# A change to a kernel

A Trainium2 kernel in raw Bass. Each change is traced through the code before it is run; then its result is given, and at the end why.

## The inputs

From the reference program:

~~~python
D_MODEL = 1024
BATCH = 1
SEQ = 1024
DEPTH = 2
HEAD_DIM = 64
BRANCH_WIDTH = D_MODEL
A_Q_HEADS = BRANCH_WIDTH // HEAD_DIM
A_KV_HEADS = 2
A_WINDOW = 128
B_Q_HEADS = BRANCH_WIDTH // HEAD_DIM
B_KV_HEADS = 4
B_PAIRS = ((128, 1), (512, 4), (2048, 16))
N_GROUPS = len(B_PAIRS)
BLOCK = 128
ROT_DIM = HEAD_DIM // 4
ROPE_THETA = 500000.0
EPS = 1e-6
N_MIXERS = 2
N_A = (DEPTH + 1) // 2
N_B = DEPTH // 2
A_COLS = (A_Q_HEADS + 2 * A_KV_HEADS) * HEAD_DIM + BRANCH_WIDTH
B_GROUP_COLS = (B_Q_HEADS + 2 * B_KV_HEADS) * HEAD_DIM
B_COLS = N_GROUPS * B_GROUP_COLS + BRANCH_WIDTH
SCALE = HEAD_DIM ** -0.5
GRID_W = 64
CTX_LEN = 256
N_HEADS = 8
KV_HEADS = 2
GROUP = N_HEADS // KV_HEADS
HEAD_DIM_2 = D_MODEL // N_HEADS
Q_DIM = N_HEADS * HEAD_DIM_2
KV_DIM = KV_HEADS * HEAD_DIM_2
AXIS_DIM = HEAD_DIM_2 // 2
AXIS_PAIRS = AXIS_DIM // 2
ROPE_THETA_2 = 10000.0
Q_BLOCK = 128
ATTN_SCALE = 1.0 / math.sqrt(HEAD_DIM_2)
POOL_WINDOWS = (2, 4, 8, 16)
D_FF = 2816
CONV_W = 3
def setup_inputs(seed=0):
    out = dict(first_inputs(seed))
    for name, value in second_inputs(seed + 1).items():
        if name != "x":
            out[name + "_2"] = value
    return out
def setup_inputs(seed=0):
    import zlib
    import numpy as np
    out = dict(_drawn_inputs(seed))
    spreads = {}
    factors = {'norm_a': 8.0,
     'q_gain_a': 8.0,
     'k_gain_a': 8.0,
     'sinks_a': 8.0,
     'norm_b': 8.0,
     'q_gain_b': 8.0,
     'k_gain_b': 8.0,
     'g_pre_mix_2': 30.28,
     'g_post_ffn_2': 23.6,
     'g_q_2': 64.0,
     'g_k_2': 64.0,
     'b_pool_2': 200.0,
     'pool_scale_2': 200.0,
     'conv_b_2': 200.0,
     'c_2': 2.736,
     'ctx_2': 8.0,
     'c_ctx_2': 8.0,
     'b_mod_2': 8.0,
     'g_post_mix_2': 50.023,
     'g_pre_ffn_2': 8.0,
     'w_qkv_2': 8.0,
     'w_o_2': 8.0,
     'w_pool_2': 8.0,
     'w_up_2': 2.721,
     'conv_w_2': 2.99,
     'w_down_2': 2.721}
    for name, (base, spread) in spreads.items():
        noise = np.random.default_rng([zlib.crc32(name.encode()), seed]).standard_normal(out[name].shape)
        drawn = base * np.exp(spread * noise) if base else spread * noise
        out[name] = __import__('jax').numpy.asarray(drawn.astype(out[name].dtype))
    for name, factor in factors.items():
        out[name] = (out[name] * factor).astype(out[name].dtype)
    return out
~~~

## The kernel

This version passes the check below. Parts that the changes do not touch are left out, as marked.

~~~python
from contextlib import ExitStack
import numpy as np
import concourse.bass as bass
from concourse import mybir
F32 = mybir.dt.float32
F32R = mybir.dt.float32r
ALU = mybir.AluOpType
ACT = mybir.ActivationFunctionType
AX_X = mybir.AxisListType.X
P = 128
D = 1024
KT = D // P
TILES = 8
# ... lines 14 to 25 left out
CTX_TILES = 2
ALL_TILES = CTX_TILES + TILES
FT = 2816 // P
DFF = 2816
class Count:
    def __init__(self, nc, ctx, name):
        self.sem, self.base = ctx.enter_context(nc.semaphore(name)), 0
    def at(self, n):
        return self.base + n
    def passed(self, n):
        self.base += n
# ... lines 37 to 39 left out
        self.raw0 = Count(nc, ctx, "raw0")
        self.raw1 = Count(nc, ctx, "raw1")
        self.raw2 = Count(nc, ctx, "raw2")
        self.raw3 = Count(nc, ctx, "raw3")
        self.split = Count(nc, ctx, "split")
        self.split_used = Count(nc, ctx, "split_used")
        self.high = Count(nc, ctx, "high")
        self.acc = Count(nc, ctx, "acc")
        self.acc_used_dve = Count(nc, ctx, "acc_used_dve")
        self.acc_used_act = Count(nc, ctx, "acc_used_act")
        self.sq = Count(nc, ctx, "sq")
        self.sums = Count(nc, ctx, "sums")
        self.rstd = Count(nc, ctx, "rstd")
        self.staged = Count(nc, ctx, "staged")
# ... lines 54 to 57 left out
        self.lo_done = Count(nc, ctx, "lo_done")
# ... lines 59 to 86 left out
        self.up_hi = Count(nc, ctx, "up_hi")
        self.up_lo = Count(nc, ctx, "up_lo")
# ... lines 89 to 102 left out
        self.loads = Count(nc, ctx, "loads")
    def sb(self, stack, name, shape, dt=F32):
        self.n += 1
        return stack.enter_context(self.nc.sbuf_tensor(f"{name}_{self.n}", shape, dt))
def bcast(ap, n):
    return ap.unsqueeze(2).broadcast_to([ap.shape[0], ap.shape[1], n])
class Weights:
    RING = 4
    HALVES = 2
    def __init__(self, core, st, w, chunk0=0):
        self.core, self.w, self.chunk0, self.cw = core, w, chunk0, w.shape[3]
        self.raw = core.sb(st, "w_raw", [P, self.HALVES, KT // self.HALVES, self.cw])
        self.hi = core.sb(st, "w_hi", [P, self.RING, self.cw], F32R)
        self.lo = core.sb(st, "w_lo", [P, self.RING, self.cw], F32R)
    def load(self, sp, c, h):
        KH = KT // self.HALVES
        sp.dma_start(self.raw[:, h], self.w[self.chunk0 + c, :, h * KH:(h + 1) * KH, :])\
          .then_inc((self.core.raw0, self.core.raw1)[h].sem, 16)
    def split(self, pool, c, k):
        core, KH = self.core, KT // self.HALVES
# ... lines 123 to 129 left out
        pool.nop(nofuse=True)
        pool.tensor_tensor(self.lo[:, s], self.raw[:, h, k % KH], self.hi[:, s].bitcast(F32), ALU.subtract)\
            .then_inc(core.split.sem, 1)
    def first_loads(self, sp):
        for h in range(self.HALVES):
            self.load(sp, 0, h)
    def split_one(self, pool, k):
        core = self.core
        pool.wait_ge(core.raw0.sem, core.raw0.at(16))
        pool.nop(nofuse=True)
        raw, hi, lo = (x.rearrange("p o n -> p (o n)") for x in
                       (self.raw[:, 0, bass.ds(k, 1)], self.hi[:, bass.ds(k, 1)], self.lo[:, bass.ds(k, 1)]))
        pool.tensor_copy(hi, raw).then_inc(core.high.sem, 1)
        pool.wait_ge(core.high.sem, core.high.at(k + 1))
        pool.nop(nofuse=True)
        pool.tensor_tensor(lo, raw, hi.bitcast(F32), ALU.subtract).then_inc(core.split.sem, 1)
    def first_splits(self, pool, done=0):
        for k in range(done, self.RING):
            self.split(pool, 0, k)
def project(core, T, tokens_of, mtiles, weights, chunks, dest, add=False, side=None, store=None):
    nc, (t_hi, t_lo) = core.nc, T
    RING, HALVES = weights.RING, weights.HALVES
# ... lines 152 to 160 left out
    cw, w_hi, w_lo = weights.cw, weights.hi, weights.lo
    with ExitStack() as st:
        if side:
            side.buffers(st)
        with nc.Block() as block:
            @block.sync
            def _(sp):
                if side:
                    side.sync(sp, 0)
                def stores(c):
                    for m in range(mtiles):
                        used, each = (core.acc_used_dve, even) if m % 2 == 0 else (core.acc_used_act, odd)
# ... lines 173 to 187 left out
            def _(pool):
                def splits(c, first):
                    for k in range(first, KT):
                        if k == RING - 1:
                            pool.wait_ge(core.acc.sem, core.acc.at(c * mtiles + 1))
                        else:
                            done = k + 1 if k < RING - 1 else k
# ... lines 195 to 200 left out
            def _(pe):
                pe.nop().then_inc(core.split_used.sem, RING - 1)
                pe.nop().then_inc(core.acc.sem, 1)
                def products(c):
                    for k in range(KT):
                        pe.wait_ge(core.split.sem, core.split.at(c * KT + k + 1))
                        for m in range(mtiles):
                            if k == 0:
                                used, n = ((core.acc_used_dve, m) if add else
                                           ((core.acc_used_dve, core.acc_used_act)[m % 2], m // 2))
                                each = even if (add or m % 2 == 0) else odd
# ... lines 212 to 273 left out
class Stage:
    def __init__(self, core, source):
        self.core, self.source = core, source
    def buffers(self, st, tiles):
        core = self.core
        self.tiles = tiles
# ... lines 280 to 287 left out
        core = self.core
# ... lines 289 to 293 left out
        core, ss, rs = self.core, self.ss[:, s:s + 1], self.rs[:, s:s + 1]
        pool.wait_ge(core.sq.sem, core.sq.at(m + 1))
        pool.nop(nofuse=True)
        pool.wait_ge(core.staged.sem, core.staged.at(m + 1))
        pool.nop(nofuse=True)
        pool.tensor_scalar(rs, ss, 1.0 / D, EPS, ALU.mult, ALU.add).then_inc(core.links_pool.sem, 1)
        pool.wait_ge(core.links_pool.sem, core.links_pool.at(m + 1))
        pool.nop(nofuse=True)
# ... lines 302 to 305 left out
        core = self.core
# ... lines 307 to 310 left out
    def passed(self):
        core = self.core
# ... lines 313 to 319 stand in the diff
        rows = core.sb(st, "rows", [P, 2, D])
        tmp = core.sb(st, "columns", [P, 2, KT, P])
        stage.buffers(st, tiles)
        with nc.Block() as block:
# ... lines 324 to 358 left out
            def _(dve):
                dve.nop().then_inc(core.turned_used.sem, 4)
                dve.nop().then_inc(core.staged.sem, 2)
                with dve.Fori(0, pairs) as i:
# ... lines 363 to 378 left out
                    for s in range(2):
                        m = 2 * i + s
                        dve.wait_ge(core.hi_done.sem, core.hi_done.at(m + 1))
                        if plain is None:
                            cols = bass.ds(m * P, P)
                            dve.tensor_tensor(T[1][:, :, cols], tmp[:, s], T[0][:, :, cols].bitcast(F32), ALU.subtract)\
                               .then_inc(core.lo_done.sem, 1)
                            dve.wait_ge(core.lo_done.sem, core.lo_done.at(m + 1))
            @block.tensor
            def _(pe):
                with pe.Fori(0, pairs) as i:
                    for s in range(2):
                        m = 2 * i + s
                        pe.wait_ge(core.staged.sem, core.staged.at(m + 3))
                        for b in range(2):
                            pe.wait_ge(core.turned_used.sem, core.turned_used.at(2 * m + b + 1))
                            for k in range(4):
                                last = nc.tensor.transpose(core.ps[:, 2 * s + b, k * P:(k + 1) * P],
                                                           rows[:, s, (4 * b + k) * P:(4 * b + k + 1) * P], core.ident[:])
                            last.then_inc(core.turned.sem, 1)
            @block.sync
# ... lines 400 to 406 stand in the diff
    core.turned_used.passed(2 * tiles + 4)
    core.hi_done.passed(tiles)
    if shift is not None:
        core.shifted.passed(tiles)
    if plain is None:
        core.lo_done.passed(tiles)
class Merged(Stage):
    def __init__(self, core, u, gate):
        self.core, self.u, self.gate, self.ng = core, u, gate, len(u)
    def buffers(self, st, tiles):
        core, ng = self.core, self.ng
        self.tiles = tiles
# ... lines 419 to 427 left out
        core = self.core
# ... lines 429 to 438 left out
        sem, n = (self.core.ready0, self.core.ready1)[s], 16 * (self.ng + 1)
        eng.wait_ge(sem.sem, sem.at(n * i + n))
    def act(self, act, i, s, m):
        core = self.core
# ... lines 443 to 451 left out
    def rows(self, s, g):
        return self.U[:, s, g, :, 0:QUAD * HD].rearrange("p u (h d) -> p u h d", d=HD)
    def factor(self, s, g):
        return self.w[:, s, g].unsqueeze(3).broadcast_to([P, UNITS, QUAD, HD])
    def pool(self, pool, i, s, m):
        core = self.core
# ... lines 458 to 467 left out
        core, ng = self.core, self.ng
# ... lines 469 to 490 left out
        core, w, ng = self.core, self.w[:, s], self.ng
# ... lines 492 to 508 left out
    def passed(self):
        core, n, ng = self.core, self.tiles, self.ng
        for c, k in ((core.ready0, 8 * (ng + 1)), (core.ready1, 8 * (ng + 1)), (core.stage_act, 1),
                     (core.sums, 1), (core.links_dve, 7 if ng > 1 else 1)):
            c.passed(k * n)
        if ng > 1:
            for c, k in ((core.mins, 1), (core.expo, 1), (core.hidden, 2 * (ng - 1)), (core.least, 1), (core.stage_pool, ng - 1)):
                c.passed(k * n)
class Rows(Stage):
    def buffers(self, st, tiles):
        self.tiles = tiles
# ... lines 520 to 527 left out
    def passed(self):
        pass
def heads(core, tiles, rows, nh, hd, gain, rotated=None):
    nc, pairs = core.nc, tiles // 2
    with ExitStack() as st:
        sq = core.sb(st, "head_squares", [P, 2, nh * hd])
# ... lines 534 to 540 left out
            def _(act):
                with act.Fori(0, pairs) as i:
                    for s in range(2):
                        m = 2 * i + s
                        act.wait_ge(core.staged.sem, core.staged.at(m + 1))
                        act.activation(sq[:, s], rows(m), ACT.Square).then_inc(core.sq.sem, 1)
# ... lines 547 to 605 left out
UNITS = QH // QUAD
UCOLS = (QUAD + 2) * HD
UOUT = QUAD * HD + 2 * QUAD
class Group:
    def __init__(self, dilation, first, prev, gain, rotary, masks, result, sink=None):
        self.tokens_of, self.prev = tokens_by(dilation), prev
        self.gain, self.rotary, self.masks, self.sink = gain, rotary, masks, sink
        view = {1: "u (t r) n -> u t r n", 4: "u (b r c) n -> u c b r n", 16: "u (r c) n -> u c r n"}[dilation]
        sizes = {1: {"r": P}, 4: {"b": 2, "c": 4}, 16: {"c": TILES}}[dilation]
        self.dilation, self.result = dilation, result.rearrange(view, **sizes)
        self.first = first
# ... lines 617 to 620 left out
def mixer(core, T, w, groups):
# ... lines 622 to 626 left out
    QK = (QUAD + 1) * HD
    sinks = groups[0].sink is not None
    stored = (core.stored0, core.stored1, core.stored2, core.stored3)
    with ExitStack() as st:
        raw = core.sb(st, "w_raw", [P, KT, UCOLS])
        w_hi = core.sb(st, "w_hi", [P, 2, KT, UCOLS], F32R)
        w_lo = core.sb(st, "w_lo", [P, 2, KT, UCOLS], F32R)
        z = core.sb(st, "z", [P, 4, UCOLS])
        sq = core.sb(st, "squares", [P, QK])
# ... lines 636 to 656 left out
        class At:
            def __init__(self, i, t, group, unit):
                self.i, self.t, self.g, self.unit = i, t, group, unit
                self.par, self.q = t % 2, t % 4
                self.prev = group.prev(t) if group else False
                self.slots = (0, 1) if self.prev else (self.par,)
        def walk(eng, step):
# ... lines 664 to 666 left out
                    def at(stage, t=t, i=i):
                        lag = LAG[stage]
                        if isinstance(i, int) and not 0 <= i - lag < ITEMS:
                            return None
                        group = cur if t >= lag else before
                        if group is None:
                            return None
                        return At(i - lag, (t - lag) % TILES, group, u if t >= lag else u - 1)
                    step(eng, at, t, i, u, more)
            before = None
            for n, group in enumerate(groups):
                first = n * UNITS
# ... lines 679 to 691 left out
        with nc.Block() as block:
            @block.sync
            def _(sp):
                KH = KT // 2
                def load(u, h):
                    sp.dma_start(raw[:, h * KH:(h + 1) * KH], w[u, :, h * KH:(h + 1) * KH]).then_inc((core.raw0, core.raw1)[h].sem, 16)
# ... lines 698 to 715 left out
                sp.wait_ge(core.split.sem, core.split.at(KH))
                load(1, 0)
                walk(sp, step)
                for s in stored:
                    sp.wait_ge(s.sem, s.at(16 * ITEMS // 4 + 16))
            @block.gpsimd
            def _(pool):
                def split(u, k):
                    pool.tensor_copy(weights(w_hi, u, k), raw[:, k]).then_inc(core.high.sem, 1)
                    pool.wait_ge(core.high.sem, core.high.at(u * KT + k + 1))
                    pool.nop(nofuse=True)
                    pool.tensor_tensor(weights(w_lo, u, k), raw[:, k], weights(w_hi, u, k).bitcast(F32), ALU.subtract)\
                        .then_inc(core.split.sem, 1)
                def step(pool, at, t, i, u, more):
                    if more:
                        if t % (KT // 2) == 0:
                            half = (core.raw0, core.raw1)[t // (KT // 2)]
                            pool.wait_ge(half.sem, half.at(u * 16 + 32))
                            pool.nop(nofuse=True)
                        if t == 0 and not (isinstance(u, int) and u == 0):
                            pool.wait_ge(core.acc.sem, core.acc.at(i))
# ... lines 737 to 739 left out
                    if a:
# ... lines 741 to 749 left out
                        pool.tensor_tensor(zz[:, :, 0], by_cos[:, :, 0], by_sin[:, :, 1], ALU.subtract).then_inc(core.rot_pool.sem, 1)
# ... lines 751 to 759 left out
                    a = at("split")
                    if a:
                        pool.wait_ge(core.acc_used_act.sem, core.acc_used_act.at(a.i + 2))
                        if not (isinstance(a.i, int) and a.i < TILES):
# ... lines 764 to 773 stand in the diff
                def project_part(a, t, ks):
                    for k in ks:
                        if t == 0:
                            pe.wait_ge(core.split.sem, core.split.at(a.i + k + 1))
                        if k == 0:
                            pe.wait_ge(core.acc_used_act.sem, core.acc_used_act.at(a.i + 1))
                        hi, lo = a.g.tokens_of(t_hi, k, t), a.g.tokens_of(t_lo, k, t)
# ... lines 781 to 783 left out
                    if ks[-1] == KT - 1:
                        last.then_inc(core.acc.sem, 1)
# ... lines 786 to 835 left out
            @block.scalar
# ... lines 837 to 842 stand in the diff
                        act.wait_ge(core.kq_turned.sem, core.kq_turned.at(2 * a.i + 1))
                        act.activation(qT[:], qbank, ACT.Copy).then_inc(core.kq_out_act.sem, 1)
                    a = at("square")
                    if a:
                        act.wait_ge(core.acc_used_act.sem, core.acc_used_act.at(a.i + 2))
                        if not (isinstance(a.i, int) and a.i < 1):
                            act.wait_ge(core.sums.sem, core.sums.at(a.i))
                        act.activation(sq[:], z[:, a.q, 0:QK], ACT.Square).then_inc(core.sq.sem, 1)
# ... lines 851 to 874 left out
                    if a:
# ... lines 876 to 879 left out
                        act.activation(dst, src, ACT.Copy).then_inc(core.probs_t_act.sem, 1)
                    a = at("project")
                    if a:
                        act.wait_ge(core.acc.sem, core.acc.at(a.i + 1))
# ... lines 884 to 886 left out
                        act.activation(z[:, a.q], zbank, ACT.Copy).then_inc(core.acc_used_act.sem, 1)
                walk(act, step)
            @block.vector
            def _(dve):
# ... lines 891 to 893 left out
                dve.nop().then_inc(core.probs_t.sem, 4)
# ... lines 895 to 900 stand in the diff
                        dve.wait_ge(core.scores.sem, core.scores.at(a.i + 1))
# ... lines 902 to 904 left out
                        dve.nop(nofuse=True)
# ... lines 906 to 940 left out
                    if a:
# ... lines 942 to 944 left out
                        dve.tensor_tensor(k_hl[:, a.par, 1], z[:, a.q, QUAD * HD:QK].unsqueeze(1).broadcast_to([P, 2, HD]),
                                          k_hl[:, a.par, 0], ALU.subtract).then_inc(core.kq_rows.sem, 1)
# ... lines 947 to 954 left out
                    if a:
# ... lines 956 to 959 left out
                        dve.wait_ge(core.pv.sem, core.pv.at(a.i + 1 + 2))
                        dve.tensor_copy(U[:, a.q, 0:QUAD * HD], o_bank).then_inc(core.heads_out.sem, 1)
                walk(dve, step)
    n = ITEMS
    for c, each, more in ((core.split, 1, 0), (core.high, 1, 0), (core.acc, 1, 0), (core.acc_used_act, 1, 1), (core.sq, 1, 0),
                          (core.sums, 1, 0), (core.rstd, 1, 0), (core.rot_dve, 1, 0), (core.links_dve, 1, 0),
                          (core.staged, 2, 0), (core.links_pool, 2, 0), (core.rot_pool, 2, 0), (core.kq_hi, 2, 0),
                          (core.kq_rows, 2, 0), (core.kq_turned, 2, 0), (core.kq_out_act, 1, 0), (core.kq_out_dve, 1, 0),
                          (core.values, 1, 0), (core.scores, 1, 0), (core.least, 4, 4), (core.probs, 4, 0),
                          (core.probs_t, 2, 4), (core.probs_t_dve, 1, 1), (core.probs_t_act, 1, 1), (core.pv, 1, 2),
                          (core.heads_out, 1, 1), (core.stored0, 4, 16), (core.stored1, 4, 16), (core.stored2, 4, 16),
                          (core.stored3, 4, 16), (core.raw0, 2, 0), (core.raw1, 2, 0)):
        c.passed(each * n + more)
# ... lines 973 to 975 left out
def turn_keys(core, rows, kT_hi, kT_lo):
    nc = core.nc
# ... lines 978 to 991 stand in the diff
                    for s in range(2):
                        m = 2 * i + s
                        pe.wait_ge(core.staged.sem, core.staged.at(m + 1))
                        pe.wait_ge(core.lo_done.sem, core.lo_done.at(m + 1))
                        for g in range(KV2):
                            last = nc.tensor.transpose(core.ps[:, s, g * P:(g + 1) * P],
                                                       staged[:, s, g * HD2:(g + 1) * HD2], core.ident[:])
                        last.then_inc(core.turned.sem, 1)
# ... lines 1000 to 1005 stand in the diff
                        act.activation(kT_hi[:, :, bass.ds(m * P, P)],
                                       core.ps[:, s, 0:KV2 * P].rearrange("p (g t) -> p g t", t=P), ACT.Copy)\
                           .then_inc(core.hi_done.sem, 1)
            @block.vector
            def _(dve):
                dve.nop().then_inc(core.lo_done.sem, 2)
                with dve.Fori(0, ALL_TILES // 2) as i:
                    for s in range(2):
                        m = 2 * i + s
                        dve.wait_ge(core.hi_done.sem, core.hi_done.at(m + 1))
                        cols = bass.ds(m * P, P)
                        dve.tensor_tensor(kT_lo[:, :, cols], core.ps[:, s, 0:KV2 * P].rearrange("p (g t) -> p g t", t=P),
                                          kT_hi[:, :, cols].bitcast(F32), ALU.subtract).then_inc(core.lo_done.sem, 1)
# ... lines 1019 to 1022 left out
def latent_attention(core, q, kT_hi, kT_lo, v):
    nc = core.nc
    KEYS = ALL_TILES * P
    SCALE = 1.0 / float(np.sqrt(HD2))
    GROUPS = [range(0, 4), range(4, 8), range(8, 10)]
    PARTS = [(0, 512), (512, 1024), (1024, KEYS)]
# ... lines 1029 to 1114 left out
            def _(pool):
                pool.tensor_copy(qs[:].rearrange("p h d -> p (h d)"), q(0)).then_inc(core.kq_rows.sem, 1)
                with pool.Fori(1, TILES) as t:
                    pool.wait_ge(core.kq_turned.sem, core.kq_turned.at(2 * t))
                    pool.nop(nofuse=True)
                    pool.tensor_copy(qs[:].rearrange("p h d -> p (h d)"), q(t)).then_inc(core.kq_rows.sem, 1)
# ... lines 1121 to 1189 left out
    for c, total_count in ((core.kq_rows, TILES), (core.kq_turned, 2 * TILES), (core.kq_hi, 2 * TILES),
                           (core.kq_out_dve, 2 * TILES), (core.scores, n), (core.least, n), (core.mins, n),
# ... lines 1192 to 1204 stand in the diff
        cv = core.sb(st, "convolved", [P, TOK])
        ex = core.sb(st, "hidden", [P, TOK])
        g_hi = core.sb(st, "hidden_hi", [P, 2, TOK], F32R)
        g_lo = core.sb(st, "hidden_lo", [P, 2, TOK], F32R)
        raws = (core.raw0, core.raw1)
        downs = (core.raw2, core.raw3)
        def steps(eng, step):
            step(eng, 0, 0, first=True)
            with eng.Fori(0, (FT - 2) // 2) as i:
                step(eng, 2 * i + 1, 1)
                step(eng, 2 * i + 2, 0)
            step(eng, FT - 1, 1, last=True)
        with nc.Block() as block:
# ... lines 1218 to 1227 stand in the diff
                        sp.wait_ge(core.up_lo.sem, core.up_lo.at(f - 1))
                        sp.wait_ge(core.down_lo.sem, core.down_lo.at(f - 1))
                        load(f, s)
            @block.gpsimd
            def _(pool):
                def up(f, s):
                    pool.wait_ge(core.up_hi.sem, core.up_hi.at(f + 1))
                    pool.nop(nofuse=True)
                    pool.tensor_tensor(up_lo[:, s], up_raw[:, s], up_hi[:, s].bitcast(F32), ALU.subtract)\
                        .then_inc(core.up_lo.sem, 1)
                def down(f, s):
                    pool.wait_ge(core.down_hi.sem, core.down_hi.at(f + 1))
                    pool.nop(nofuse=True)
                    pool.tensor_tensor(down_lo[:, s], down_raw[:, s], down_hi[:, s].bitcast(F32), ALU.subtract)\
                        .then_inc(core.down_lo.sem, 1)
                def step(pool, f, s, first=False, last=False):
# ... lines 1244 to 1250 stand in the diff
                def up(f, s, first=False):
                    act.wait_ge(raws[s].sem, raws[s].at(8 * (f - s) + 16))
                    if not first:
                        act.wait_ge(core.val.sem, core.val.at(f - 1))
                    act.activation(up_hi[:, s], up_raw[:, s], ACT.Copy).then_inc(core.up_hi.sem, 1)
                def step(act, f, s, first=False, last=False):
                    if not last:
                        up(f + 1, 1 - s, first=first)
                    act.wait_ge(downs[s].sem, downs[s].at(8 * (f - s) + 16))
                    act.wait_ge(core.out_done.sem, core.out_done.at(16 * f + 16))
                    act.activation(down_hi[:, s], down_raw[:, s], ACT.Copy).then_inc(core.down_hi.sem, 1)
                    act.wait_ge(core.gate.sem, core.gate.at(f + 1))
                    act.wait_ge(core.val_used.sem, core.val_used.at(f + 1))
                    act.activation(cv[:], core.ps[:, 0:2, :].rearrange("p b n -> p (b n)"), ACT.Identity,
                                   scale=conv[:, 1, bass.ds(f, 1)], bias=conv[:, 3, bass.ds(f, 1)]).then_inc(core.gate_mid.sem, 1)
                    act.wait_ge(core.gate_used.sem, core.gate_used.at(2 * f + 3))
                    act.wait_ge(core.g_lo.sem, core.g_lo.at(f + 1))
# ... lines 1268 to 1274 stand in the diff
                dve.nop().then_inc(core.val_used.sem, 1)
# ... lines 1276 to 1307 left out
            def _(pe):
                pe.nop().then_inc(core.out_done.sem, 32)
                def up(f, s):
# ... lines 1311 to 1334 left out
                def step(pe, f, s, first=False, last=False):
                    up(f, s)
                    if not first:
                        down(f - 1, 1 - s)
# ... lines 1339 to 1344 stand in the diff
              core.gate_mid, core.expo, core.g_hi):
        c.passed(FT)
    core.gate_used.passed(2 * FT + 1)
    core.val_used.passed(FT + 1)
    core.g_lo.passed(FT + 1)
# ... lines 1350 to 1356 stand in the diff
        ss = core.sb(st, "sum_sq", [P, TILES])
        rs = core.sb(st, "rstd", [P, TILES])
        prev = core.sb(st, "old_rows", [P, 2, D]) if old is not None else None
        with nc.Block() as block:
            @block.scalar
            def _(act):
                for m in range(TILES):
                    if m >= 2:
                        act.wait_ge(core.sq.sem, core.sq.at(m - 1))
                    act.activation(junk[:, m % 2], y(m), ACT.Square, accum_out=ss[:, m:m + 1]).then_inc(core.sq.sem, 1)
            @block.gpsimd
            def _(pool):
                for m in range(TILES):
                    pool.wait_ge(core.sq.sem, core.sq.at(m + 1))
# ... lines 1371 to 1378 left out
            def _(dve):
                for m in range(TILES):
# ... lines 1381 to 1384 left out
                    if old is None:
                        dve.tensor_tensor(x(m), x(m), y(m), ALU.add).then_inc(core.staged.sem, 1)
                    else:
# ... lines 1388 to 1400 stand in the diff
    core.links_dve.passed(TILES)
    core.staged.passed(TILES)
    if old is not None:
        core.ready0.passed(16 * TILES // 2)
        core.ready1.passed(16 * TILES // 2)
def copies(core, pairs):
    with core.nc.Block() as block:
        @block.sync
        def _(sp):
            for dst, src in pairs:
                sp.dma_start(dst, src).then_inc(core.loads.sem, 16)
            sp.wait_ge(core.loads.sem, core.loads.at(16 * len(pairs)))
    core.loads.passed(16 * len(pairs))
def turn_vectors(core, packed, cols):
    nc, n = core.nc, packed.shape[0] // P
    with ExitStack() as st:
        rows = core.sb(st, "vector_rows", [P, n, P])
        with nc.Block() as block:
            @block.sync
            def _(sp):
                sp.dma_start(rows[:], packed.rearrange("(n p) c -> p n c", p=P)).then_inc(core.loads.sem, 16)
            @block.tensor
            def _(pe):
                pe.wait_ge(core.loads.sem, core.loads.at(16))
                for i in range(n):
                    last = nc.tensor.transpose(core.ps[:, 0, i * P:(i + 1) * P], rows[:, i], core.ident[:])
                last.then_inc(core.turned.sem, 1)
            @block.vector
            def _(dve):
                dve.wait_ge(core.turned.sem, core.turned.at(1))
                dve.tensor_copy(cols[:], core.ps[:, 0, 0:n * P]).then_inc(core.links_dve.sem, 1)
# ... lines 1432 to 1437 left out
        def _(act):
            act.activation(out, c, ACT.Silu)
class Modulation:
    CW = 512
    def __init__(self, core, vectors, w, chunk0, chunks, outs, shifts):
        self.core, self.vectors, self.w, self.chunk0, self.chunks = core, vectors, w, chunk0, chunks
        self.outs, self.shifts, self.nv, self.half = outs, shifts, len(vectors), chunks // 2
        assert self.half % 2 == 0
    def buffers(self, st):
        self.raw = self.core.sb(st, "mod_weights", [P, 2, KT, self.CW])
        self.sums = self.core.sb(st, "mod_sums", [P, self.chunks, self.nv, self.CW])
    def sync(self, sp, c):
        core = self.core
# ... lines 1451 to 1457 left out
        core, nv, links = self.core, self.nv, self.core.links_dve
# ... lines 1459 to 1472 left out
        core, nc = self.core, self.core.nc
# ... lines 1474 to 1482 left out
        core = self.core
# ... lines 1484 to 1488 left out
    def passed(self):
        core, n = self.core, self.chunks
        for c, count in ((core.ready0, 8 * n), (core.ready1, 8 * n), (core.up_used, n + 2), (core.turned, 1),
                         (core.links_dve, self.nv * KT * n)):
            c.passed(count)
# ... lines 1494 to 1496 left out
        def _(dve):
            dve.tensor_scalar(out, scale, 1.0, None, ALU.add).then_inc(core.links_dve.sem, 1)
            dve.wait_ge(core.links_dve.sem, core.links_dve.at(1))
            dve.tensor_tensor(out, out, gain, ALU.mult).then_inc(core.links_dve.sem, 1)
    core.links_dve.passed(2)
def rows_of_product(core, a, b, out):
    nc = core.nc
    with ExitStack() as st:
        ab = core.sb(st, "product", [P, KT])
        diag = core.sb(st, "diagonals", [P, KT, P])
        with nc.Block() as block:
            @block.vector
            def _(dve):
                dve.tensor_tensor(ab[:], a, b, ALU.mult).then_inc(core.links_dve.sem, 1)
                dve.wait_ge(core.links_dve.sem, core.links_dve.at(1))
                for k in range(KT):
                    dve.tensor_scalar(diag[:, k], core.ident[:], ab[:, k:k + 1], None, ALU.mult).then_inc(core.staged.sem, 1)
                dve.wait_ge(core.turned.sem, core.turned.at(1))
                dve.tensor_copy(out, core.ps[:, 0:2, :].rearrange("p b n -> p (b n)")).then_inc(core.links_dve.sem, 1)
            @block.tensor
            def _(pe):
                pe.wait_ge(core.staged.sem, core.staged.at(KT))
                for k in range(KT):
                    last = nc.tensor.matmul(core.ps[:, k // 4, (k % 4) * P:(k % 4 + 1) * P], core.ones[:], diag[:, k],
                                            start=True, stop=True)
                last.then_inc(core.turned.sem, 1)
    core.links_dve.passed(2)
    core.staged.passed(KT)
    core.turned.passed(1)
def pool_windows(core, h, inv_count):
    nc, TOK, PAD = core.nc, TILES * P, 8
# ... lines 1528 to 1533 stand in the diff
            @block.sync
            def _(sp):
                sp.dma_start(inv[:], inv_count.rearrange("g n -> (g n)").partition_broadcast(P).rearrange("p (g n) -> p g n", n=TOK))\
                  .then_inc(core.loads.sem, 16)
            def program(eng, e):
                links = engines[e]
                done = [0]
                def link(ins):
                    done[0] += 1
                    ins.then_inc(links.sem, 1)
                    eng.wait_ge(links.sem, links.at(done[0]))
# ... lines 1545 to 1553 stand in the diff
                    step, at, n = 1, 0, TOK + 2 * PAD
                    while step < SIZES[g]:
# ... lines 1556 to 1566 left out
            def _(dve):
                counts[0] = program(dve, 0)
            @block.gpsimd
            def _(pool):
                counts[1] = program(pool, 1)
# ... lines 1572 to 1617 left out
def build(nc, I, out, stop=None):
    with ExitStack() as ctx:
        core = Core(nc, ctx)
        core.ps = ctx.enter_context(nc.psum_tensor("ps", [P, 8, 512], F32))
        core.ident = core.sb(ctx, "identity", [P, P])
        core.ones = core.sb(ctx, "ones", [P, P])
        core.minus_half = core.sb(ctx, "minus_half", [P, 32])
        vec = core.sb(ctx, "vectors", [P, VECTOR_ROWS])
        nsink = core.sb(ctx, "minus_sinks", [P, QH])
        mod = [core.sb(ctx, f"modulation{i}", [P, 48]) for i in range(2)]
        mod_ctx = core.sb(ctx, "modulation_ctx", [P, 48])
        sc = core.sb(ctx, "silu_c", [P, 2, KT])
        pre = core.sb(ctx, "pre_gain", [P, KT])
        X = core.sb(ctx, "x", [P, TILES, D])
        def vcol(name, i=0, n=8):
            return vec[:, VECTORS[name] + 8 * i:VECTORS[name] + 8 * i + n]
        def x_tile(m):
# ... lines 1635 to 1637 left out
        x_dram = nc.dram_tensor("x_kept", (P, TILES, D), F32, kind="Internal").ap()
        def ended():
            with nc.Block() as block:
                @block.sync
                def _(sp):
                    for m in range(TILES):
                        sp.dma_start(out[0, m * P:(m + 1) * P, :], X[:, m]).then_inc(core.loads.sem, 16)
                    sp.wait_ge(core.loads.sem, core.loads.at(16 * TILES))
        with nc.Block() as block:
            @block.vector
            def _(dve):
                dve.memset(core.ones[:], 1.0)
                dve.memset(core.minus_half[:], -0.5)
# ... lines 1651 to 1655 left out
            def _(dve):
                dve.tensor_scalar(nsink[:], nsink[:], -1.0, None, ALU.mult)
                dve.tensor_copy(sc[:, 0], vcol("c"))
                dve.tensor_copy(sc[:, 1], vcol("c_ctx"))
# ... lines 1660 to 1663 left out
        def group(st, n, first, dilation, prev, gain_dram, masks, sink=None):
# ... lines 1665 to 1668 left out
                def _(dve):
                    dve.tensor_scalar(gain[:, 0], gain[:, 0], -HD ** -0.5, None, ALU.mult)
# ... lines 1671 to 1682 left out
        def mixer_out(ng, w_out, side):
            with ExitStack() as st:
                T = split_columns(st)
# ... lines 1686 to 1691 left out
        with ExitStack() as st:
            T = split_columns(st)
# ... lines 1694 to 1698 left out
        with ExitStack() as st:
            T = split_columns(st)
# ... lines 1701 to 1709 left out
        with ExitStack() as st:
            kv_rows = core.sb(st, "kv_rows", [P, ALL_TILES, 2 * KV2 * HD2])
            q_rows = core.sb(st, "q_rows", [P, TILES, D])
            with ExitStack() as st2:
                T = split_columns(st2)
                with ExitStack() as st3:
# ... lines 1716 to 1719 left out
                    turn(core, CTX_TILES, Stage(core, x_rows(C)), T, scale=pre[:], shift=mod_ctx[:, 0:8],
                         ahead=weights)
# ... lines 1722 to 1750 left out
            with ExitStack() as st2:
                T = split_columns(st2)
                weights = Weights(core, st2, I["w_o"])
                turn(core, TILES, Rows(core, tile_part(q_rows)(0, D)), T, ahead=weights)
                project(core, T, plain_tokens, TILES, weights, 2, lambda m, c: q_rows[:, m, bass.ds(c * 512, 512)])
            with ExitStack() as st2:
                factor = core.sb(st2, "factor", [P, D])
                rows_of_product(core, vcol("g_post_mix"), mod[0][:, 16:24], factor[:])
# ... lines 1759 to 1776 stand in the diff
        with ExitStack() as st:
            Y = core.sb(st, "pool_rows", [P, TILES, D])
            h = core.sb(st, "pool_columns", [P, KT, TILES * P])
            gained(core, pre[:], vcol("g_pre_mix", 1), mod[1][:, 8:16])
            turn(core, TILES, Stage(core, x_rows(X)), scale=pre[:], shift=mod[1][:, 0:8], plain=h)
            pool_windows(core, h, I["inverse_counts"])
            with ExitStack() as st2:
                w = core.sb(st2, "w_pool", [P, 4, 2, 256])
                shift = core.sb(st2, "b_pool", [P, D])
                scale = core.sb(st2, "pool_scale", [P, D])
                copies(core, [(w[:], I["w_pool"]), (shift[:], I["b_pool"].partition_broadcast(P)),
                              (scale[:], I["pool_scale"].partition_broadcast(P))])
                pool_product(core, h, w, shift, scale, lambda m: Y[:, m])
            with ExitStack() as st2:
                factor = core.sb(st2, "factor", [P, D])
                rows_of_product(core, vcol("g_post_mix", 1), mod[1][:, 16:24], factor[:])
# ... lines 1793 to 1800 stand in the diff
            if isinstance(m, int):
                return Z[:, m, a:b]
            return Z[:, bass.ds(m, 1), a:b].rearrange("p o n -> p (o n)")
        return rows
    return columns
def x_rows(X):
    return tile_part(X)(0, D)
# ... lines 1808 to 1838 left out
def laid_out(a):
    rows = [a["norm_a"], a["norm_b"], a["g_pre_mix_2"], a["g_post_mix_2"], a["g_pre_ffn_2"], a["g_post_ffn_2"], a["b_mod_2"]]
# ... lines 1841 to 1845 left out
    w_up = a["w_up_2"].reshape(2, KT, P, 2, FT, P).transpose(0, 4, 2, 1, 3, 5).reshape(2, FT, P, KT, 2 * P)
# ... lines 1847 to 1874 left out
~~~

## The check

Each version is built for the chip and then run in the instruction-level simulator with its race detector on. The run must end, and the outputs must be finite and agree with the reference within bounds. A version can fail by a data race, a semaphore race, a deadlock, NaN or inf, wrong values, a read of memory that it has not written, or a refusal by the build. The simulator fills memory that was never written with NaN and refuses most reads of bytes that still belong to an earlier tile.

## Change 1, to the kernel above

~~~diff
--- before.py
+++ after.py
@@ -313,7 +313,7 @@
         core.sq.passed(self.tiles)
         core.rstd.passed(self.tiles + 2)
         core.links_pool.passed(self.tiles)
-def turn(core, tiles, stage, T=None, scale=None, shift=None, plain=None, ahead=None):
+def turn(core, tiles, stage, T=None, scale=None, shift=None, plain=None, ahead=None, kept=None):
     nc = core.nc
     pairs = tiles // 2
     with ExitStack() as st:
@@ -400,7 +400,12 @@
             def _(sp):
                 if ahead:
                     ahead.first_loads(sp)
+                if kept:
+                    sp.dma_start(*kept).then_inc(core.loads.sem, 16)
+                    sp.wait_ge(core.loads.sem, core.loads.at(16))
                 stage.sync(sp)
+    if kept:
+        core.loads.passed(16)
     stage.passed()
     core.staged.passed(tiles + 2)
     core.turned.passed(2 * tiles)
@@ -764,10 +769,6 @@
                             pool.wait_ge(core.pv.sem, core.pv.at(a.i - 6 + 2))
                         pool.nop(nofuse=True)
                         pool.tensor_copy(vs[:, a.t], z[:, a.q, QK:UCOLS]).then_inc(core.values.sem, 1)
-                pool.wait_ge(core.raw0.sem, core.raw0.at(16))
-                pool.wait_ge(core.raw1.sem, core.raw1.at(16))
-                for k in range(KT):
-                    split(0, k)
                 walk(pool, step)
             @block.tensor
             def _(pe):
@@ -837,6 +838,10 @@
             def _(act):
                 act.nop().then_inc(core.acc_used_act.sem, 1)
                 act.nop().then_inc(core.probs_t_act.sem, 1)
+                for k in range(KT):
+                    half = (core.raw0, core.raw1)[k // (KT // 2)]
+                    act.wait_ge(half.sem, half.at(16))
+                    act.activation(w_hi[:, 0, k], raw[:, k], ACT.Copy).then_inc(core.high.sem, 1)
                 def step(act, at, t, i, u, more):
                     a = at("turn")
                     if a:
@@ -895,6 +900,9 @@
                 dve.nop().then_inc(core.pv.sem, 2)
                 for s in stored:
                     dve.nop().then_inc(s.sem, 16)
+                for k in range(KT):
+                    dve.wait_ge(core.high.sem, core.high.at(k + 1))
+                    dve.tensor_tensor(w_lo[:, 0, k], raw[:, k], w_hi[:, 0, k].bitcast(F32), ALU.subtract).then_inc(core.split.sem, 1)
                 def step(dve, at, t, i, u, more):
                     a = at("score")
                     if a:
@@ -978,14 +986,6 @@
     with ExitStack() as st:
         staged = core.sb(st, "key_rows", [P, 2, KV2 * HD2])
         with nc.Block() as block:
-            @block.gpsimd
-            def _(pool):
-                with pool.Fori(0, ALL_TILES // 2) as i:
-                    for s in range(2):
-                        m = 2 * i + s
-                        pool.wait_ge(core.lo_done.sem, core.lo_done.at(m + 1))
-                        pool.nop(nofuse=True)
-                        pool.tensor_copy(staged[:, s], rows(m)).then_inc(core.staged.sem, 1)
             @block.tensor
             def _(pe):
                 with pe.Fori(0, ALL_TILES // 2) as i:
@@ -1000,6 +1000,8 @@
             @block.scalar
             def _(act):
                 with act.Fori(0, ALL_TILES // 2) as i:
+                    for s in range(2):
+                        act.activation(staged[:, s], rows(2 * i + s), ACT.Copy).then_inc(core.staged.sem, 1)
                     for s in range(2):
                         m = 2 * i + s
                         act.wait_ge(core.turned.sem, core.turned.at(m + 1))
@@ -1192,13 +1194,37 @@
                            (core.probs, n), (core.probs_t, 3 * n), (core.probs_t_dve, 2 * n), (core.probs_t_act, n),
                            (core.pv, n), (core.heads_out, n + 1), (core.links_dve, n)):
         c.passed(total_count)
-def conv_ffn(core, T, y, w_up, w_down, conv):
+class UpWeights:
+    PARTS = 4
+    def __init__(self, core, st, w):
+        self.core, self.w = core, w
+        self.raw = core.sb(st, "up_raw", [P, 2, KT, 2 * P])
+        self.hi = core.sb(st, "up_hi", [P, 2, KT, 2 * P], F32R)
+        self.lo = core.sb(st, "up_lo", [P, 2, KT, 2 * P], F32R)
+    def load(self, sp, f, s):
+        sp.dma_start(self.raw[:, s], self.w[f]).then_inc((self.core.raw0, self.core.raw1)[s].sem, 16)
+    def first_loads(self, sp):
+        self.load(sp, 0, 0)
+    def split_one(self, pool, n):
+        core, ks = self.core, bass.ds(n * (KT // self.PARTS), KT // self.PARTS)
+        pool.wait_ge(core.raw0.sem, core.raw0.at(16))
+        pool.nop(nofuse=True)
+        raw, hi, lo = self.raw[:, 0, ks], self.hi[:, 0, ks], self.lo[:, 0, ks]
+        pool.tensor_copy(hi, raw).then_inc(core.high.sem, 1)
+        pool.wait_ge(core.high.sem, core.high.at(n + 1))
+        pool.nop(nofuse=True)
+        pool.tensor_tensor(lo, raw, hi.bitcast(F32), ALU.subtract).then_inc(core.split.sem, 1)
+    def first_splits(self, pool, done):
+        assert done == self.PARTS
+        core = self.core
+        pool.wait_ge(core.split.sem, core.split.at(self.PARTS))
+        pool.nop().then_inc(core.up_hi.sem, 1)
+        pool.nop().then_inc(core.up_lo.sem, 1)
+def conv_ffn(core, T, y, up_weights, w_down, conv):
     nc, (t_hi, t_lo) = core.nc, T
     TOK = TILES * P
     with ExitStack() as st:
-        up_raw = core.sb(st, "up_raw", [P, 2, KT, 2 * P])
-        up_hi = core.sb(st, "up_hi", [P, 2, KT, 2 * P], F32R)
-        up_lo = core.sb(st, "up_lo", [P, 2, KT, 2 * P], F32R)
+        up_raw, up_hi, up_lo = up_weights.raw, up_weights.hi, up_weights.lo
         down_raw = core.sb(st, "down_raw", [P, 2, D])
         down_hi = core.sb(st, "down_hi", [P, 2, D], F32R)
         down_lo = core.sb(st, "down_lo", [P, 2, D], F32R)
@@ -1218,10 +1244,11 @@
             @block.sync
             def _(sp):
                 def load(f, s):
-                    sp.dma_start(up_raw[:, s], w_up[f]).then_inc(raws[s].sem, 16)
+                    up_weights.load(sp, f, s)
                     sp.dma_start(down_raw[:, s], w_down[f]).then_inc(downs[s].sem, 16)
-                load(0, 0)
-                load(1, 1)
+                up_weights.load(sp, 1, 1)
+                for f in range(2):
+                    sp.dma_start(down_raw[:, f], w_down[f]).then_inc(downs[f].sem, 16)
                 with sp.Fori(1, FT // 2) as i:
                     for s in range(2):
                         f = 2 * i + s
@@ -1244,7 +1271,6 @@
                     if not last:
                         up(f + 1, 1 - s)
                     down(f, s)
-                up(0, 0)
                 steps(pool, step)
             @block.scalar
             def _(act):
@@ -1268,7 +1294,6 @@
                     act.activation(ex[:], cv[:], ACT.Silu).then_inc(core.expo.sem, 1)
                     act.wait_ge(core.val_used.sem, core.val_used.at(f + 2))
                     act.activation(g_hi[:, s], ex[:], ACT.Copy).then_inc(core.g_hi.sem, 1)
-                up(0, 0, first=True)
                 steps(act, step)
             @block.vector
             def _(dve):
@@ -1339,6 +1364,8 @@
                 steps(pe, step)
                 down(FT - 1, 1)
     half = 16 * (FT // 2)
+    core.high.passed(up_weights.PARTS)
+    core.split.passed(up_weights.PARTS)
     for c in raws + downs:
         c.passed(half)
     for c in (core.up_hi, core.up_lo, core.down_hi, core.down_lo, core.gate, core.val,
@@ -1350,7 +1377,7 @@
     core.out_used.passed(16 * FT + 4)
     core.out_done.passed(16 * FT + 32)
     core.links_dve.passed(TILES)
-def add_normed(core, y, factor, x, old=None):
+def add_normed(core, y, factor, x, old=None, result=None):
     nc = core.nc
     with ExitStack() as st:
         junk = core.sb(st, "squares", [P, 2, D])
@@ -1388,13 +1415,20 @@
                         sem = (core.ready0, core.ready1)[m % 2]
                         dve.wait_ge(sem.sem, sem.at(16 * (m // 2) + 16))
                         dve.tensor_tensor(x(m), prev[:, m % 2], y(m), ALU.add).then_inc(core.staged.sem, 1)
-            if old is not None:
-                @block.sync
-                def _(sp):
-                    for m in range(TILES):
+            @block.sync
+            def _(sp):
+                for m in range(TILES):
+                    if old is not None:
                         if m >= 2:
                             sp.wait_ge(core.staged.sem, core.staged.at(m - 1))
                         sp.dma_start(prev[:, m % 2], old(m)).then_inc((core.ready0, core.ready1)[m % 2].sem, 16)
+                if result:
+                    for m in range(TILES):
+                        sp.wait_ge(core.staged.sem, core.staged.at(m + 1))
+                        sp.dma_start(result(m), x(m)).then_inc(core.loads.sem, 16)
+                    sp.wait_ge(core.loads.sem, core.loads.at(16 * TILES))
+    if result:
+        core.loads.passed(16 * TILES)
     core.sq.passed(TILES)
     core.links_pool.passed(TILES)
     core.rstd.passed(TILES)
@@ -1528,6 +1562,7 @@
     SIZES = (2, 4, 8, 16)
     with ExitStack() as st:
         engines = [core.links_dve, core.links_pool]
+        slices = ((0, 1, 2, 3, 4, 5), (6, 7))
         buf = [[core.sb(st, f"windows{e}{n}", [P, TOK + 2 * PAD]) for n in range(2)] for e in range(2)]
         inv = core.sb(st, "inverse_counts", [P, len(SIZES), TOK])
         with nc.Block() as block:
@@ -1545,9 +1580,9 @@
                 eng.wait_ge(core.loads.sem, core.loads.at(16))
                 for b in buf[e]:
                     link(eng.memset(b[:], 0.0))
-                for k in range(e, KT, 2):
+                for k in slices[e]:
                     g = k // 2
-                    if k >= 2:
+                    if k != slices[e][0]:
                         link(eng.memset(buf[e][0][:, 0:PAD], 0.0))
                         link(eng.memset(buf[e][0][:, PAD + TOK:], 0.0))
                     link(eng.tensor_copy(buf[e][0][:, PAD:PAD + TOK], h[:, k]))
@@ -1759,18 +1794,19 @@
                 add_normed(core, lambda m: q_rows[:, m], factor[:], x_tile)
         if stop == "c":
             return ended()
-        def feed_forward(i):
-            copies(core, [(x_dram, X[:])])
+        def feed_forward(i, result=None):
             with ExitStack() as st:
                 T = split_columns(st)
                 gained(core, pre[:], vcol("g_pre_ffn", i), mod[i][:, 32:40])
-                turn(core, TILES, Stage(core, x_rows(X)), T, scale=pre[:], shift=mod[i][:, 24:32])
+                up_weights = UpWeights(core, st, I["w_up"][i])
+                turn(core, TILES, Stage(core, x_rows(X)), T, scale=pre[:], shift=mod[i][:, 24:32], ahead=up_weights,
+                     kept=(x_dram, X[:]))
                 conv = vec[:, VECTORS[f"conv{i}"]:VECTORS[f"conv{i}"] + 4 * FT].rearrange("p (a f) -> p a f", a=4)
-                conv_ffn(core, T, X, I["w_up"][i], I["w_down"][i], conv)
+                conv_ffn(core, T, X, up_weights, I["w_down"][i], conv)
             with ExitStack() as st:
                 factor = core.sb(st, "factor", [P, D])
                 rows_of_product(core, vcol("g_post_ffn", i), mod[i][:, 40:48], factor[:])
-                add_normed(core, x_tile, factor[:], x_tile, old=lambda m: x_dram[:, m])
+                add_normed(core, x_tile, factor[:], x_tile, old=lambda m: x_dram[:, m], result=result)
         feed_forward(0)
         if stop == "d":
             return ended()
@@ -1793,8 +1829,7 @@
                 add_normed(core, lambda m: Y[:, m], factor[:], x_tile)
         if stop == "e":
             return ended()
-        feed_forward(1)
-        ended()
+        feed_forward(1, lambda m: out[0, m * P:(m + 1) * P, :])
 def tile_part(Z):
     def columns(a, b):
         def rows(m):
~~~

### Trace

1. Hunks in order.
- `turn` gains `kept`: one SP DMA on `loads`, base moved by 16.
- `mixer`, pool: the unit 0 splits and their waits on `raw0`/`raw1` go.
- `mixer`, scalar: 8 copies into `w_hi[:, 0, k]`, each incrementing `high`.
- `mixer`, vector: 8 subtractions into `w_lo[:, 0, k]`, each waiting on `high` and incrementing `split`.
- `turn_keys`: the `staged` copies move from pool to scalar, and the pool's `lo_done` wait goes.
- `UpWeights`: `up_raw/hi/lo` allocated before `turn`; chunk 0 split there on `high` and `split`; `conv_ffn` loses `load(0, 0)` and both `up(0, 0)` calls and passes the two counts.
- `add_normed`: SP block always present, with optional stores on `loads`.
- `pool_windows`: vector takes k=0..5, pool takes 6 and 7.
- `feed_forward`: passes `kept` and `result`; the final `ended()` is dropped.

2. `kept`. SP issues `x_dram <- X`, then waits `loads.at(16)` before the block ends. Does anything overwrite X meanwhile? `turn` allocates `rows` and `tmp` and writes T in its printed lines; `conv_ffn` writes X only in a later block. The previous reader of `x_dram`, in `add_normed`, was waited for through `ready0`/`ready1` by the vector engine. Closed by `sp.wait_ge(core.loads.sem, core.loads.at(16))`.

3. `mixer` first trips, base 0. ACT: k=0..3 wait `raw0 >= 16`, k=4..7 wait `raw1 >= 16`; `high` goes 1..8. DVE: k waits `high >= k+1` and raises `split` to k+1. PE at t=0 waits `split.at(a.i + k + 1)`, so 1..8. Taken alone, the data order is sound: hi, then lo, then PE.

4. Who else increments `high` and `split`? The pool's `split(u, k)` does: `pool.tensor_copy(...).then_inc(core.high.sem, 1)`, then `wait_ge(high.at(u * KT + k + 1))`, then `.then_inc(core.split.sem, 1)`. Before the change, the pool also did unit 0, so its own program and waits put increments 1..8 ahead of 9. Now the pool enters `walk(pool, step)` at once. In the first trip, t=0 and u=0, with `more` true since further units follow, it waits `half.at(u * 16 + 32)`, so `raw0 >= 32`. The wait on `acc` is excluded by `not (isinstance(u, int) and u == 0)`. The split call itself is in the left-out lines 737 to 739; by the counts, it can only be of unit 1.

5. What does `raw0 >= 32` order? SP issues `load(1, 0)` after `split.at(KH)`, so 4. That gives DVE k=0..3, which gives ACT k=0..3. It says nothing about ACT k=4..7, which wait on `raw1 >= 16`, a separate DMA. Even where the first `raw1` load has landed, ACT's copies of k=4..7 need not be done when the second `raw0` load lands.

6. Follow that schedule. `high`=4, `split`=4, unit 1's first half has landed and ACT is still at k=4. The pool copies `w_hi` for unit 1, k=0, and `high` becomes 5. The vector's `wait_ge(core.high.sem, core.high.at(5))`, meant for ACT's copy of k=4, is now met. DVE then reads `w_hi[:, 0, 4]` with no edge from ACT's write. Different increments from unordered engines can meet one wait. Is a pool increment ordered behind ACT's fifth by any printed line? None between `walk` and the copy names `high`, `split` or `raw1` at t=0.

7. The same question for `split`. The pool's subtraction waits `high >= 9`, which needs all 8 of ACT's increments plus its own. So ACT is complete, but DVE's k=4..7 may not be. The pool's increment can then meet PE's `split.at(5)` to `split.at(8)`. A second wait is exposed in the same way. Other preloaded counts, such as `dve.nop().then_inc(core.pv.sem, 2)`, do not bear on this: they precede an event whose producer depends on DVE's later output, whereas here the two producers run side by side.

8. `turn_keys`. ACT writes `staged[:, 0]` and `staged[:, 1]` with no wait. At i=1, can PE still be reading tiles 0 and 1? ACT's i=0 trip waited `turned.at(1)` and `turned.at(2)`, which the last transposes raise after reading. `staged` reaches 2, 4, ... 10, and PE waits for m+1 with `lo_done.at(m + 1)` guarding PSUM. No cycle: ACT fills both slots before waiting for either. Closed by `act.wait_ge(core.turned.sem, core.turned.at(m + 1))`.

9. `UpWeights`. n=0..3 cover k pairs 0-1 to 6-7, if the hidden pool loop calls `split_one` once per pair; 8 tiles make 4 pairs, agreeing with the assert. After `split >= 4`, the pool increments `up_hi` and `up_lo` to 1, so f=1 expects 2 as before. `raw0` gets f=0 in `turn` and 10 more, 11·16 = `half`; `raw1` gets f=1 first. `high` and `split` each pass 4. Space: 48 KiB is now live beside `rows` and `tmp` (16 KiB), T (64) and X (32), replacing nothing larger than what `conv_ffn` held beside it; no near-limit total can be formed.

10. `add_normed`. With both `old` and `result`, SP first issues all the loads, waiting on `staged.at(m - 1)`; DVE needs only loads already issued. The stores then wait `staged.at(m + 1)`, so they read finished rows, and `loads.at(128)` closes the block. The remaining calls leave an empty SP body, which asks for nothing.

11. `pool_windows`. Do vector slices 0..5 leave stale pads? `k != slices[e][0]` resets both pads of buffer 0 for every later slice, and each engine clears both buffers at first. The counts come from `done`, so they follow the new split. The window loop itself is left out.

12. Weighing. The values likely come out right on a typical schedule, since four ACT copies are short beside a new weight load. The order is nevertheless missing: pool increments of `high` and `split` for unit 1 are unordered with ACT's and DVE's last four for unit 0. That hole is in the first mixer, before the other hunks matter. The stale read of `w_hi` is its consequence; the first thing to report is the semaphore wait that either increment can meet. The remaining doubt is whether an unseen line in the pool's step restores the order.

Verdict before the run: it fails with a semaphore race (chance of passing: 14 in 100).

### Result

The version failed with a semaphore race.

~~~text
SemaphoreRace: Pool (I-1199) increments semaphore 106:high from 24 to 25 and is not ordered after DVE (I-4713)'s wait for it >= 21, which can be met by Activation (I-4018) (incremented it to 21) and also by this update: on hardware the wait may pass after either.
~~~

## Trying a fix

Step 6 found it. With `high` at base 16, DVE's wait for 21 is k=4, ACT's fifth copy raises 21, and Pool's 24 to 25 is unit 1, k=0. Pool must start behind DVE's eighth subtraction; that closes step 7's `split` hole too.

~~~diff
--- before.py
+++ after.py
@@ -770,4 +770,6 @@
                         pool.nop(nofuse=True)
                         pool.tensor_copy(vs[:, a.t], z[:, a.q, QK:UCOLS]).then_inc(core.values.sem, 1)
+                pool.wait_ge(core.split.sem, core.split.at(KT))
+                pool.nop(nofuse=True)
                 walk(pool, step)
             @block.tensor
~~~

`split.at(KT)` is reached only after DVE's eight `high` waits, so every later Pool increment of `high` follows them. Pool's `split` increments follow the eight that PE and SP count, which is also safe. No count or space changes, and neither ACT nor DVE needs Pool for unit 0, so no cycle appears. The remaining risk is a second fault in the later hunks, chiefly around `UpWeights` and its left-out caller. Chance of passing: 85 in 100.

The patched version passed the check.

The pass confirms the cure for both counts. SP's printed wait before the walk counts four (`split.at(KH)`); whether a wait in its walk counts eight is in left-out lines, and the order holds either way. Given up is an overlap: Pool's first splits of unit 1 no longer run beside DVE's last ones of unit 0. The other hunks passed with it, none tested alone, and the patched version was not run on a chip.

## Why change 1 failed

The rule behind the message: an increment that a counting wait did not count, but that can meet it in place of one that it counted, must be ordered after that wait, or after the increments that it counted. In the patched version `high` has both orders, because `split.at(KT)` follows ACT's eight copies and DVE's eight waits, and `split` has the second. For `high` alone, a Pool wait for ACT's eighth increment would have been enough. It is `split` that needs DVE's eighth subtraction before Pool's first increment of it, so "Pool must start behind DVE's eighth subtraction" in the try is stricter than the rule.

Before the change, Pool split both units in its own program, with a wait between each copy and its subtraction.

A chip could be harmed. Even with both loads landed, nothing orders ACT's copies of k=4 to 7 before Pool's increment, which can then release DVE too early.

The trace in hindsight. The verdict was right. Steps 5 and 6 decided it, reaching the very wait that the message names. Step 6 let Pool's increment make 5; the recorded one made the ninth, with the same missing order.

Step 10 is false: "The remaining calls leave an empty SP body". `feed_forward(0)` passes `old` without `result`, so SP issues eight loads there; of the printed calls, only those with neither leave the body empty.

Step 4 rested on left-out lines for Pool's split of unit 1, which the message now supports. Step 9 rested on a hidden `split_one` loop, and step 12's "short beside a new weight load" was a guess.

The second hole, on `split` in step 7, was not reported; the patched version closes it with the same wait. Its pass settles the other hunks for the simulator only.

To carry over. When the first units of a counted job move to other engines while the old engine keeps the later units on the same semaphore, check for each low wait whether the old engine's first increment is ordered after it or after the increments it counts, and whether the ordering covers every half of the load.
